# A change to a kernel

A Trainium2 kernel in raw Bass. Each change is traced through the code before it is run; then its result is given, and at the end why.

## The inputs

From the reference program:

~~~python
D_MODEL = 2048
BATCH = 1
SEQ = 512
DEPTH = 1
CTX_LEN = 256
GRID_W = 64
S5_WIDTH = 1024
S5_GROUP = 16
S5_GROUPS = S5_WIDTH // S5_GROUP
S5_STATE = 64
HY_WIDTH = 1024
HY_BANDS = 16
HY_POS_DIM = 1 + 2 * HY_BANDS
HY_HIDDEN = 64
HY_DECAY_TARGET = 1e-2
HY_FAST_PCT = 0.3
HY_SLOW_PCT = 1.5
SHORT_CONV = 3
D_FF = -(-8 * D_MODEL // (3 * 256)) * 256
IN_COLS = S5_WIDTH + 3 * HY_WIDTH + 2 * D_MODEL
N_ADA = 6
EPS = 1e-6
DT_MIN = 1e-3
DT_MAX = 1e-1
kernel_name = "hybrid_s5_hyena_prefix_dit_block"
~~~

The reference program's inputs, by name, type and shape:

~~~text
x: float32 [1, 512, 2048]
c: float32 [1, 2048]
ctx: float32 [1, 256, 2048]
c_ctx: float32 [2048]
w_ada: float32 [1, 2048, 12288]
b_ada: float32 [1, 12288]
norm_mix: float32 [1, 2048]
w_in: float32 [1, 2048, 8192]
s5_a_re: float32 [1, 2, 64, 64]
s5_a_im: float32 [1, 2, 64, 64]
s5_log_dt: float32 [1, 2, 64]
s5_b_re: float32 [1, 2, 64, 64, 16]
s5_b_im: float32 [1, 2, 64, 64, 16]
s5_c_re: float32 [1, 2, 64, 16, 64]
s5_c_im: float32 [1, 2, 64, 16, 64]
s5_d: float32 [1, 1024]
w_glu: float32 [1, 1024, 4096]
hy_conv_w: float32 [1, 3, 3072]
hy_conv_b: float32 [1, 3072]
hy_f1_w: float32 [1, 33, 64]
hy_f1_b: float32 [1, 64]
hy_f1_freq: float32 [1, 64]
hy_f2_w: float32 [1, 64, 64]
hy_f2_b: float32 [1, 64]
hy_f2_freq: float32 [1, 64]
hy_f3_w: float32 [1, 64, 2048]
hy_decay: float32 [1, 2, 1024]
hy_bias: float32 [1, 1024]
w_hy_out: float32 [1, 1024, 2048]
w_out: float32 [1, 2048, 2048]
norm_ffn: float32 [1, 2048]
w_ffn_in: float32 [1, 2048, 11264]
w_ffn_out: float32 [1, 5632, 2048]
norm_f: float32 [2048]
~~~

## The kernel

This version passes the check below. Parts that the changes do not touch are left out, as marked.

~~~python
import math
from contextlib import contextmanager
import numpy as np
import concourse.bass as bass
from concourse import mybir
P = 128
D = 2048
SEQ = 512
CTX = 256
GRID = 64
S5W = 1024
HYW = 1024
STATE = 64
GROUP = 16
HID = 64
BANDS = 16
POSD = 1 + 2 * BANDS
DFF = 5632
EPS = 1e-6
KT = D // P
ST = S5W // P
NPAIR = S5W // 32
NDQ = 2 * NPAIR
CH = 8
NC_CTX = CTX // CH
NC_LAT = SEQ // CH
NCH = NC_CTX + NC_LAT
UNIT = KT * P
QTILES = DFF // P // 4
UNIT2 = QTILES * P
N_ADA = 96
N_ADA0 = 32
U_IN = 0
U_TAB = 64
U_MRG = 68
U_OUT = 100
U_FFN = 116
U_QUARTER = 2 * QTILES + KT
V_NM, V_NF, V_NO, V_C, V_CC, V_BADA = 0, 16, 32, 48, 64, 80
V_CW, V_CB, V_HB, V_D4, V_NEGT, NVEC = 176, 248, 272, 280, 312, 316
F32 = mybir.dt.float32
F32R = mybir.dt.float32r
ALU = mybir.AluOpType
ACT = mybir.ActivationFunctionType
MUL, ADD, SUB = ALU.mult, ALU.add, ALU.subtract
MAGIC = 12582912.0
# ... lines 47 to 49 left out
PI_SAFE = 3.1415925
class Chain:
    def __init__(self, eng, sem):
        self.eng, self.sem, self.base, self.k = eng, sem, 0, 0
    def mark(self, ins):
        ins.then_inc(self.sem, 1)
        self.k += 1
    def wait(self):
        self.eng.wait_ge(self.sem, self.base + self.k)
    def link(self, ins):
        self.mark(ins)
        self.wait()
    @contextmanager
    def loop(self, lo, hi, marks):
        start = self.base + self.k
        with self.eng.Fori(lo, hi) as i:
            self.base, self.k = start + (i - lo) * marks, 0
            yield i
            assert self.k == marks, (self.k, marks)
        self.base, self.k = start + (hi - lo) * marks, 0
def block_kernel(nc, vecs_d, w_as_d, w_am_d, w_ar_d, w_in_d, w_glu_d, w_hy_d, w_out_d, w_fi_d, w_fo_d, x_d, ctx_d,
# ... lines 71 to 74 left out
    def at(name, off_kb, shape, dt=F32):
        return nc.alloc_sbuf_tensor_at(name, shape, dt, offset=base + int(off_kb * kb))
# ... lines 77 to 96 left out
    taps_s = at("taps_sum", 78, [P, 4, HYW])
    x_raw = at("x_raw", 94, [P, KT, SEQ])
    taps_d = at("taps_dif", 126, [P, 4, HYW])
    decay = at("decay", 142, [P, 2 * HYW])
# ... lines 101 to 108 left out
    T = [at(f"tmp{j}", 16 + 2 * j, [P, 512]) for j in range(16)]
# ... lines 110 to 121 left out
    X = at("states", 62, [P, NCH, 2, NDQ])
# ... lines 123 to 126 left out
    BL = [at(f"b_lam{d}", 16 + 2 * d, [P, 2, CH, 32]) for d in range(2)]
    MT = [at(f"m_in{d}", 20 + 2 * d, [P, 4, P]) for d in range(2)]
    prod = [at(f"prod{j}", 24 + 1.25 * j, [P, 2, CH + 1, GROUP]) for j in range(4)]
    CL = [[at(f"c_lam{j}{d}", (30, 16, 198, 110)[j] + 2.5 * d, [P, 2, CH + 1, 32]) for d in range(2)] for j in range(4)]
    BB = [[at(f"b_rep{j}{d}", (35, 37, 115, 46)[j] + d, [P, 2, 4, 32]) for d in range(2)] for j in range(4)]
    TL = [at(f"toeplitz{par}", 39 + 2 * par, [P, 2, CH, 32]) for par in range(2)]
    rec = at("rec", 44, [P, 2, 2, NDQ])
    XR = [at(f"states_back{j}", (43, 43.5, 45, 45.5)[j], [P, 2, NC_LAT]) for j in range(4)]
# ... lines 135 to 162 left out
    ps = [nc.alloc_psum_tensor(f"ps{j}", [P, 512], F32) for j in range(8)]
# ... lines 164 to 168 left out
    f1w = at("f1w", 38, [POSD, HID])
    f2w = at("f2w", 38.5, [HID, HID])
    fpar = at("fpar", 39, [HID, 4])
    pwt = at("pow_b_tmp", 39.5, [P, 2, CH, NPAIR])
    pw = at("pow_tmp", 42, [P, 2, CH + 1, NDQ])
    def sem(name):
        return nc.alloc_semaphore(name)
    s_vec, s_par, s_filt, s_tabf, s_x, s_ctx = (sem(n) for n in
        ("vec_loaded", "s5a_loaded", "filter_loaded", "tabf_loaded", "x_loaded", "ctx_loaded"))
    s_pos = sem("postab_loaded")
    as_in = [sem(f"ada_shift_loaded{j}") for j in range(4)]
    am_in = [sem(f"ada_scale_loaded{j}") for j in range(2)]
    as_used, am_used, ada1_used = sem("ada_shift_used"), sem("ada_scale_used"), sem("ada1_used")
    as_red, am_row, am_ps = sem("shift_reduced"), sem("scale_rows_ready"), sem("scale_psum")
    s_rs, c_mod, cv_, ch_, cl_ = (sem(n) for n in
        ("ctx_rstd_ready", "mod_coef_ready", "hc_ready", "hc_hi_ready", "hc_lo_ready"))
    ada1_in = [sem(f"ada1_loaded{j}") for j in range(2)]
    w_in = [sem(f"w_loaded{j}") for j in range(2)]
    w_hi, w_lo, w_used = sem("w_hi_ready"), sem("w_lo_ready"), sem("w_used")
    dch, ach, pch = sem("dve_chain"), sem("act_chain"), sem("pool_chain")
    s_silu = sem("silu_c_ready")
    acc1_red = sem("ada1_acc_reduced")
    s_h1p, s_h1a, s_h1 = sem("filter_psum"), sem("filter_arg"), sem("filter_sin")
    f3_ps, f3_free, s_win, s_tap = sem("f3_psum"), sem("f3_free"), sem("window_ready"), sem("taps_ready")
    s_absd = sem("decay_abs")
    kf_ps, kf_free = sem("kf_psum"), sem("kf_evac")
    kf_out = [sem(f"kf_stored{j}") for j in range(2)]
    lam_z, lam_s = sem("lam_arg"), sem("lam_sin")
    s_xp, s_xpo, s_sq, s_squ = sem("xp_ready"), sem("xp_stored"), sem("square_ready"), sem("square_used")
    s_var, s_sqrt = sem("var_ready"), sem("sqrt_ready")
    s_ss = sem("sumsq_psum")
    s_cmod, s_hv, s_hh, s_hl = sem("const_ready"), sem("h_ready"), sem("h_hi_ready"), sem("h_lo_ready")
    u_fa, u_fd = sem("u_evac_act"), sem("u_evac_dve")
    hy_free = sem("hy_free")
    g_free = sem("gate_free")
    g_st = [sem(f"gate_stored{j}") for j in range(2)]
    s_bc = sem("s5bc_loaded")
    u4a, u4d = sem("u4_act"), sem("u4_dve")
    bl_rd = [sem(f"blam_ready{d}") for d in range(2)]
    cl_rd = [sem(f"clam_ready{d}") for d in range(2)]
    bl_tr, mt_rd, xs_ps, xs_ev = (sem(n) for n in ("blam_transposed", "m_in_ready", "x_psum", "x_stored"))
    rec_dn = sem("scan_done")
    s_bneg, s_zero = sem("s5b_conjugated"), sem("s5_tables_cleared")
    bb_rd, l_ps, tl_a, tl_d, y_ps, y_ev = (sem(n) for n in
        ("brep_ready", "taps_psum", "toepl_act", "toepl_dve", "y_psum", "y_stored"))
    ych, ycd, gel, ygh, ygl = (sem(n) for n in ("ych_act", "ych_dve", "gelu_ready", "yg_hi_ready", "yg_lo_ready"))
    tab_h, tab_l = sem("tab_hi_ready"), sem("tab_lo_ready")
    ut_ps, ut_h, ut_l = sem("uT_psum"), sem("uT_hi_ready"), sem("uT_lo_ready")
    pq_ps, pq_ev, k_in = sem("spec_psum"), sem("spec_free"), [sem(f"kf_in{j}") for j in range(2)]
    yv, yh, yl = sem("Y_ready"), sem("Y_hi_ready"), sem("Y_lo_ready")
    cv_ps, cv_free, ov, oh, ol = (sem(n) for n in ("conv_psum", "conv_free", "hyo_ready", "hyo_hi_ready", "hyo_lo_ready"))
    gt_in = [sem(f"gates_loaded{j}") for j in range(2)]
    m_sg, m_free, m_sum, m_hi, m_lo = (sem(n) for n in
        ("glu_sigmoid", "merge_free", "merged_ready", "merged_hi_ready", "merged_lo_ready"))
    xa_in = [sem(f"xacc_loaded{j}") for j in range(4)]
    o_free = sem("out_free")
    s_acc = sem("acc_ready")
    s_hm = sem("h_scaled")
    fa_free, ft_rd, fh_rd, fl_rd = (sem(n) for n in
        ("ffn_a_free", "ffn_prod_ready", "ffn_hi_ready", "ffn_lo_ready"))
    fd_free = sem("ffn_out_free")
    o_rd, s_out = sem("out_ready"), sem("out_stored")
    def halves(tensor, ri, idx0, idx1):
        return [tensor[64 * g:64 * g + 64, ri, idx0:idx1, 16 * g:16 * g + 16] for g in range(2)]
    gates_v = gates_d.rearrange("(g m) p t -> g m p t", g=2)
    with nc.Block() as block:
# ... lines 235 to 303 left out
        def _(pool):
# ... lines 305 to 310 left out
            link = chain.link
            tt, ts = pool.tensor_tensor, pool.tensor_scalar
            pool.memset(ones[:, :], 1.0).then_inc(s_cmod, 1)
            for g in range(4):
                pool.dma_start(x_raw[:, 4 * g:4 * g + 4, :], x_d[:, 4 * g:4 * g + 4, :]).then_inc(s_x, 16)
            pool.dma_start(postab[:, :, :], postab_d).then_inc(s_pos, 16)
            pool.dma_start(c_raw[:, :, :], ctx_d).then_inc(s_ctx, 16)
            for g in range(4):
                pool.wait_ge(s_xp, 4 * g + 4)
                pool.dma_start(xp_d[:, 4 * g:4 * g + 4, :], x_raw[:, 4 * g:4 * g + 4, :]).then_inc(s_xpo, 16)
            pool.wait_ge(s_rs, 1)
            for k in range(KT):
                ins = tt(c_raw[:, k, :], c_raw[:, k, :], rs_c[:, :], MUL)
            link(ins)
            for st in range(8):
                f, cs = st // 2, st % 2
                pool.wait_ge(kf_free, st + 1)
                for half in range(2):
                    pool.dma_start(kf_d[f, cs, :, 512 * half:512 * half + 512],
                                   T[12 + 2 * (st % 2) + half][:, :]).then_inc(kf_out[st % 2], 16)
            pool.wait_ge(c_mod, 1)
            for i in range(KT // 2):
                for b in range(2):
                    k = 2 * i + b
                    ts(T[10 + b][:, 0:CTX], c_raw[:, k, :], mul_c[:, k:k + 1], mod_c[:, k:k + 1],
                       MUL, ADD).then_inc(cv_, 1)
                for b in range(2):
                    k = 2 * i + b
                    pool.wait_ge(ch_, k + 1)
                    tt(hc_lo[:, k, :], T[10 + b][:, 0:CTX], hc_hi[:, k, :].bitcast(F32), SUB).then_inc(cl_, 1)
                pool.wait_ge(cl_, 2 * i + 2)
            for e in range(2):
                pool.dma_start(ada1[e][:, :], w_ar_d[e]).then_inc(ada1_in[e], 16)
            with pool.Fori(1, 64) as g:
                for e in range(2):
# ... lines 346 to 350 left out
            pool.wait_ge(s_bc, 32)
            link(ts(s5b[:, :, 1, :], s5b[:, :, 1, :], -1.0, None, MUL))
            pool.sem_inc(s_bneg, 1)
            pool.wait_ge(s_zero, 1)
            def table(q, dst, pows, modes, n, tP, tQ, free, ready):
                tt(tP[:, :, 0:n, :], pows, modes, MUL)
                tt(tQ[:, 0, 0:n, :], pows[:, 0], modes[:, 1], MUL)
                link(tt(tQ[:, 1, 0:n, :], pows[:, 1], modes[:, 0], MUL))
                pool.wait_ge(*free)
                for ri, (src, op) in enumerate(((tP, SUB), (tQ, ADD))):
                    for g, out in enumerate(halves(dst, ri, 0, n)):
                        r = slice(64 * g, 64 * g + 64)
                        ins = tt(out, src[r, 0, 0:n, :], src[r, 1, 0:n, :], op)
                ins.then_inc(ready, 1)
                pool.wait_ge(ready, q + 1)
# ... lines 366 to 392 left out
        def _(act):
            chain = Chain(act, ach)
            def split_hi(n, half, b, cols=UNIT):
                act.wait_ge(w_in[b], 16 * (half + 1))
                act.wait_ge(w_used, n + 1)
                act.activation(hi[b][:, 0:cols], raw[b][:, 0:cols], ACT.Copy).then_inc(w_hi, 1)
# ... lines 399 to 419 left out
            for k in range(2 * KT):
                act.wait_ge(s_squ, k + 1)
                if k < KT:
                    act.wait_ge(s_xp, k + 1)
                    act.activation(sqr[k % 2][:, :], x_raw[:, k, :], ACT.Square).then_inc(s_sq, 1)
                else:
                    if k == KT:
                        act.wait_ge(s_ctx, 16)
# ... lines 428 to 430 left out
                act.activation(T[2][:, 0:w], T[1][:, 0:w], ACT.Sqrt).then_inc(s_sqrt, 1)
            act.wait_ge(s_tap, 4)
            act.wait_ge(am_used, 2 + KT)
            for j in range(4):
                ins = act.activation(row_m[0:2, 512 * j:512 * j + 512], ps[4 + j][0:2, :], ACT.Copy)
            ins.then_inc(am_row, 1)
            for st in range(8):
                act.wait_ge(kf_ps, st + 1)
                if st >= 2:
                    act.wait_ge(kf_out[st % 2], 32 * (st // 2))
                for half in range(2):
                    ins = act.activation(T[12 + 2 * (st % 2) + half][:, :], ps[2 * (st % 2) + half][:, :], ACT.Copy)
                ins.then_inc(kf_free, 1)
            act.wait_ge(c_mod, 1)
            split_hi(0, 0, 0)
            with act.Fori(0, KT // 2) as i:
                for b in range(2):
                    act.wait_ge(s_hv, 2 * i + b + 1)
                    act.activation(h_hi[:, 2 * i + b, :], T[8 + b][:, :], ACT.Copy).then_inc(s_hh, 1)
                    act.wait_ge(cv_, 2 * i + b + 1)
                    act.activation(hc_hi[:, 2 * i + b, :], T[10 + b][:, 0:CTX], ACT.Copy).then_inc(ch_, 1)
            act.wait_ge(s_hl, KT)
            act.wait_ge(cl_, KT)
            for j in range(2):
                act.wait_ge(kf_out[j], 128)
            with act.Fori(0, 4) as i:
                for b in range(2):
                    split_hi(2 * i + b + 1, i + b, 1 - b)
                    act.wait_ge(w_used, 2 + 2 * i + b + 1)
# ... lines 460 to 463 left out
            def gate_tile(i, b):
                act.wait_ge(w_used, 2 + 32 + 2 * i + b + 1)
                act.wait_ge(g_st[b], 16 * i + 16)
                act.activation(gst[b][:, :], ps[b][:, :], ACT.Sigmoid).then_inc(g_free, 1)
                act.wait_ge(g_free, 2 + 2 * i + b + 1)
                act.dma_start(gates_d[2 * i + b], gst[b][:, :]).then_inc(g_st[b], 16)
# ... lines 470 to 485 left out
            with act.Fori(0, NPAIR) as q:
# ... lines 487 to 491 left out
                for d in range(2):
# ... lines 493 to 495 left out
                    if d == 0:
                        act.activation(X[:, :, :, dq], src, ACT.Copy).then_inc(xs_ev, 1)
                    else:
                        act.activation(X[:, 0:NC_CTX, :, dq], src[:, NC_CTX - 1::-1, :], ACT.Copy)
                        act.activation(X[:, NC_CTX:NCH, :, dq], src[:, NCH - 1:NC_CTX - 1:-1, :],
                                       ACT.Copy).then_inc(xs_ev, 1)
            act.wait_ge(rec_dn, 1)
            def replicas(q, j):
                act.wait_ge(l_ps, q + 1)
                act.wait_ge(y_ps, q + 1)
                act.activation(XR[j][:, :, ::-1], X[:, NC_CTX - 1:NCH - 1, :, NPAIR + q].rearrange("p c r -> p r c"),
                               ACT.Copy)
                for d in range(2):
                    ins = act.activation(BB[j][d][:, :, :, :],
                                         bbar[:, NPAIR * d + q, :, :].unsqueeze(2).to_broadcast([P, 2, 4, 32]),
                                         ACT.Copy)
                ins.then_inc(bb_rd, 1)
            def toeplitz(q, par):
                act.wait_ge(l_ps, q + 5)
                for j in range(3):
                    for a in range(2):
                        o7 = 32 * (CH - 1 - 4 * a - j)
                        ins = act.activation(TL[par][32 * j:32 * j + 32, a, :, :].rearrange("p i h -> p (i h)"),
                                             ps[4 + 2 * par][32 * j:32 * j + 32, o7:o7 + 256], ACT.Copy)
                ins.then_inc(tl_a, 1)
# ... lines 521 to 549 left out
            def transposed_u(half):
                for t in range(4):
                    act.wait_ge(ut_ps, 4 * half + t + 1)
                    act.activation(uT_hi[:, t, :], ps[t % 2][:, :], ACT.Copy).then_inc(ut_h, 1)
            def spectrum(half):
                for f in range(4):
                    for c in range(2):
                        act.wait_ge(yv, 8 * half + 2 * f + c + 1)
                        if half and f == 0 and c == 0:
                            act.wait_ge(cv_ps, 4)
                        act.activation(Y_hi[:, c, f, :], ct[2 + c][:, :], ACT.Copy).then_inc(yh, 1)
            def conv_out(half):
                for c in range(4):
                    i = 4 * half + c
                    act.wait_ge(ov, i + 1)
                    act.activation(hyo_hi[:, i, :], ct[1][:, :], ACT.Copy).then_inc(oh, 1)
            act.wait_ge(ygl, 2)
            transposed_u(0)
            spectrum(0)
            act.wait_ge(pq_ps, 4)
            transposed_u(1)
            conv_out(0)
            spectrum(1)
            conv_out(1)
            def merge(n, m, half, mm, last=False):
                split_hi(n + 1, half, 1, 1024)
                act.wait_ge(w_used, n + 3)
                act.activation(S0[mm][:, :], ps[3 * mm + 1][:, :], ACT.Sigmoid).then_inc(m_sg, 1)
                split_hi(n + 2, half + 1, 0)
                act.wait_ge(m_sum, m + 1)
                act.activation(mg_hi[:, m, :], S1[mm][:, :], ACT.Copy).then_inc(m_hi, 1)
            split_hi(U_MRG, U_MRG // 2, 0)
            with act.Fori(0, KT // 2) as i:
                for mm in range(2):
                    merge(U_MRG + 4 * i + 2 * mm, 2 * i + mm, U_MRG // 2 + 2 * i + mm, mm)
            with act.Fori(0, KT // 2) as i:
                for b in range(2):
                    split_hi(U_OUT + 2 * i + b + 1, U_OUT // 2 + i + b, 1 - b)
            def sqrt_and_h(v):
                act.wait_ge(s_var, v + 1)
                act.activation(ct[3][:, :], ct[2][:, :], ACT.Sqrt).then_inc(s_sqrt, 1)
# ... lines 591 to 597 left out
                def pair(i, cols):
                    n, half = n0 + 2 * i, n0 // 2 + i
                    split_hi(n + 1, half, 1)
                    act.wait_ge(w_used, n + 3)
                    act.activation(f_s[:, :], ps[0][:, :], ACT.Silu).then_inc(fa_free, 1)
                    split_hi(n + 2, half + 1, 0, cols)
                    act.wait_ge(ft_rd, g0 + i + 2)
                    act.activation(a_hi[:, i, :], f_t[:, :], ACT.Copy).then_inc(fh_rd, 1)
# ... lines 606 to 617 left out
        def _(dve):
# ... lines 619 to 621 left out
            def split_lo(n, b, cols=UNIT):
                dve.wait_ge(w_hi, n + 1)
                tt(lo[b][:, 0:cols], raw[b][:, 0:cols], hi[b][:, 0:cols].bitcast(F32), SUB).then_inc(w_lo, 1)
            def reduce_angle(dst, k, src, shift):
                link(ts(k, src, 1.0 / (2 * math.pi), shift / (2 * math.pi), MUL, ADD))
                link(ts(k, k, MAGIC, MAGIC, ADD, SUB))
                link(stt(dst, k, -TWO_PI_1, src, MUL, ADD))
                link(stt(dst, k, -TWO_PI_2, dst, MUL, ADD))
                link(stt(dst, k, -TWO_PI_3, dst, MUL, ADD))
                link(ts(dst, dst, shift, PI_SAFE, ADD, ALU.min))
                return ts(dst, dst, -PI_SAFE, None, ALU.max)
            def rstd(v, sums, a, b, c, out, w):
                dve.wait_ge(s_ss, v + 1)
                link(ts(a, sums, 1.0 / D, EPS, MUL, ADD))
                dve.reciprocal(b, a).then_inc(s_var, 1)
                dve.wait_ge(s_sqrt, v + 1)
                link(tt(b, c, c, MUL))
                link(tt(b, b, a, MUL))
                link(ts(b, b, -0.5, 1.5, MUL, ADD))
                link(tt(out, b, c, MUL))
            a_re, a_im = s5a[:, 0, :], s5a[:, 1, :]
            L = [lt[:, j, :] for j in range(13)]
# ... lines 644 to 651 left out
            dve.tensor_copy(lam_rr[:, 1, :], lam_rr[:, 0, :])
            ts(lam_ii[:, 0, :], lam_ii[:, 1, :], -1.0, None, MUL)
            ts(L[9], lam_rr[:, 0, :], -1.0, None, ADD)
            tt(L[10], a_re, a_re, MUL)
            link(tt(L[11], a_im, a_im, MUL))
# ... lines 657 to 666 left out
            link(tt(L[7], L[2], L[10], MUL))
            link(ts(L[6], L[7], -1.0, None, MUL))
            dve.memset(pw[:, 0, 0, :], 1.0)
            dve.memset(pw[:, 1, 0, :], 0.0)
# ... lines 671 to 677 left out
            for d in range(2):
                cols = slice(NPAIR * d, NPAIR * d + NPAIR)
                dve.tensor_copy(pow_c[:, :, :, cols], pw[:, :, :, cols] if d == 0 else pw[:, :, ::-1, cols])
                if d == 0:
                    src, swp = pw[:, :, CH - 1::-1, cols], pw[:, ::-1, CH - 1::-1, cols]
                else:
                    src, swp = pw[:, :, 0:CH, cols], pw[:, ::-1, 0:CH, cols]
                for ri in range(2):
# ... lines 686 to 689 left out
                link(tt(pow_b[:, :, :, cols], pow_b[:, :, :, cols], pwt[:, :, :, :], ADD))
                link(ts(pow_b[:, 1, :, cols], pow_b[:, 1, :, cols], -1.0, None, MUL))
            for ri in range(2):
                dve.tensor_copy(lam8[:, 0, ri, :], pw[:, 0, CH, :])
                ts(lam8[:, 1, ri, :], pw[:, 1, CH, :], (-1.0, 1.0)[ri], None, MUL)
            dve.wait_ge(s_filt, 96)
            for layer in range(2):
                dve.wait_ge(s_h1p, layer + 1)
                link(ts(fh[1][:, :], ps[0][0:HID, :], fpar[:, 2 * layer:2 * layer + 1],
                        fpar[:, 2 * layer + 1:2 * layer + 2], ADD, MUL))
                k = T[4][0:HID, :]
                reduce_angle(fh[0][:, :], k, fh[1][:, :], 0.0).then_inc(s_h1a, 1)
            link(ts(T[5][:, :], decay[:, 0:512], -1.0, None, MUL))
            for c in range(4):
                if c:
                    link(ts(T[5][:, :], decay[:, 512 * c:512 * c + 512], -1.0, None, MUL))
                link(tt(decay[:, 512 * c:512 * c + 512], decay[:, 512 * c:512 * c + 512], T[5][:, :], ALU.max))
            dve.sem_inc(s_absd, 1)
            dve.wait_ge(s_pos, 16)
            for k in range(KT):
                if k % 4 == 0:
                    dve.wait_ge(s_x, 64) if k == 0 else None
                xk = x_raw[:, k, :].rearrange("p (r c) -> p r c", c=GRID)
                if k < 8:
                    pos = postab[:, k, 0:8].unsqueeze(2).to_broadcast([P, 8, GRID])
                else:
                    pos = postab[:, k - 8, 8:8 + GRID].unsqueeze(1).to_broadcast([P, 8, GRID])
                tt(xk, xk, pos, ADD).then_inc(s_xp, 1)
            for t in range(4):
                dve.wait_ge(f3_ps, t + 1)
                dve.wait_ge(s_win, 4 * t + 4)
                for c in range(4):
                    ins = tt(T[4 + c][:, :], ps[c][:, :], T[4 + c][:, :], MUL)
                if t == 0:
                    link(ins)
                    for c in range(2, 4):
# ... lines 726 to 732 left out
            def shift_rows(half, i):
                for j in range(4):
                    n = KT * half + 4 * i + j
                    dve.wait_ge(as_in[j], 16 * (4 * half + i + 1))
                    dve.wait_ge(as_used, 4 + n)
                    for v in range(2):
                        ins = stt(acc_s[half][:, v, :], ada_s[j][:, :], silu_c[:, bass.ds(4 * i + j, 1), v],
                                  acc_s[half][:, v, :], MUL, ADD)
                    ins.then_inc(as_used, 1)
            dve.wait_ge(s_tap, 4)
            for a in acc_s:
                ins = dve.memset(a[:, :, :], 0.0)
            link(ins)
            dve.wait_ge(s_silu, 1)
            shift_rows(0, 0)
            shift_rows(0, 1)
            rstd(0, ps[2][:, :], T[0][:, :], T[1][:, :], T[2][:, :], T[3][:, :], SEQ)
            rstd(1, ps[3][:, 0:CTX], T[0][:, 0:CTX], T[1][:, 0:CTX], T[2][:, 0:CTX], rs_c[:, :], CTX)
            dve.sem_inc(s_rs, 1)
            with dve.Fori(2, 4) as i:
                shift_rows(0, i)
            dve.wait_ge(s_xpo, 64)
            for k in range(KT):
                ins = tt(x_raw[:, k, :], x_raw[:, k, :], T[3][:, :], MUL)
            link(ins)
            with dve.Fori(0, 4) as i:
                shift_rows(1, i)
            dve.wait_ge(am_ps, 1)
            dve.wait_ge(as_red, 2)
            for v, (mod, mul) in enumerate(((mod_x, mul_x), (mod_c, mul_c))):
                for bank in range(2):
                    cols = slice(KT * bank, KT * bank + KT)
                    src = ps[5 - bank][:, 0:2 * KT].rearrange("p (m s) -> p m s", s=2)[:, :, v]
                    ins = tt(mod[:, cols], src, vecs[:, V_BADA + KT * bank:V_BADA + KT * bank + KT], ADD)
                link(ins)
                ins = stt(mul[:, :], mod[:, KT:2 * KT], 1.0, vecs[:, V_NM:V_NM + KT], ADD, MUL)
            ins.then_inc(c_mod, 1)
            dve.wait_ge(c_mod, 1)
            def first_h(lo_i, hi_i):
                with dve.Fori(lo_i, hi_i) as i:
                    for b in range(2):
                        k = 2 * i + b
                        ts(T[8 + b][:, :], x_raw[:, k, :], mul_x[:, bass.ds(k, 1)], mod_x[:, bass.ds(k, 1)],
                           MUL, ADD).then_inc(s_hv, 1)
                    for b in range(2):
                        k = 2 * i + b
                        dve.wait_ge(s_hh, k + 1)
                        tt(h_lo[:, k, :], T[8 + b][:, :], h_hi[:, k, :].bitcast(F32), SUB).then_inc(s_hl, 1)
                    dve.wait_ge(s_hl, 2 * i + 2)
            first_h(0, 2)
            split_lo(0, 0)
            first_h(2, KT // 2)
            def modulated(src, rs, tmp, mul, mod, shift0, done, dst_hi, dst_lo):
                with dve.Fori(0, KT // 2) as i:
# ... lines 787 to 789 left out
                    for b in range(2):
                        k = 2 * i + b
                        dve.wait_ge(s_hm, k + 1)
                        ts(tmp[b], tmp[b], mod[:, bass.ds(shift0 + k, 1)], None, ADD).then_inc(s_hv, 1)
                    for b in range(2):
                        k = 2 * i + b
# ... lines 796 to 798 left out
            def ada_rows(g, k0):
                for e in range(2):
                    dve.wait_ge(ada1_used, 16 * g + k0 + e + 1)
                    dve.wait_ge(ada1_in[e], 16 * (8 * g + 1) + 8 * k0)
                    stt(acc1[:, :], ada1[e][:, :], silu_c[:, bass.ds(k0 + e, 1), 0], acc1[:, :], MUL, ADD
                        ).then_inc(ada1_used, 1)
# ... lines 805 to 811 left out
            for part in range(3):
                dve.wait_ge(acc1_red, part + 1)
                link(dve.memset(acc1[:, :], 0.0))
                with chain.loop(0, 4, (4, 6, 4)[part]) as i:
                    for b in range(2):
# ... lines 817 to 828 left out
                        if part == 1:
                            dve.wait_ge(hy_free, 2 + t + 1)
                            link(tt(uh[:, c, :], uh[:, c, :], zx1[:, :], MUL))
            def gate_units(g, last):
                dve.wait_ge(acc1_red, g + 4)
                link(dve.memset(acc1[:, :], 0.0))
                for j in range(8):
                    if not (last and j == 7):
                        split_lo(32 + 8 * g + j + 1, 1 - j % 2)
                    ada_rows(4 + g, 2 * j)
            with chain.loop(0, 3, 1) as g:
                gate_units(g, False)
            gate_units(3, True)
            dve.wait_ge(acc1_red, 8)
# ... lines 843 to 858 left out
            for d in range(2):
                cols = slice(NPAIR * d, NPAIR * d + NPAIR)
                f = [pow_b[:, ri, CH - 1 if d == 0 else 0, cols].unsqueeze(2).to_broadcast([P, NPAIR, GROUP])
                     for ri in range(2)]
                m = [s5b[:, cols, ri, :] for ri in range(2)]
# ... lines 864 to 875 left out
            def table(q, dst, pows, modes, n, tP, tQ, free, ready):
                tt(tP[:, :, 0:n, :], pows, modes, MUL)
                tt(tQ[:, 0, 0:n, :], pows[:, 0], modes[:, 1], MUL)
                link(tt(tQ[:, 1, 0:n, :], pows[:, 1], modes[:, 0], MUL))
                dve.wait_ge(*free)
                for ri, (src, op) in enumerate(((tP, SUB), (tQ, ADD))):
                    for g, out in enumerate(halves(dst, ri, 0, n)):
                        r = slice(64 * g, 64 * g + 64)
                        ins = tt(out, src[r, 0, 0:n, :], src[r, 1, 0:n, :], op)
                ins.then_inc(ready, 1)
                dve.wait_ge(ready, q + 1)
            with chain.loop(0, NPAIR, 1) as q:
                table(q, BL[0], pow_b[:, :, :, q].unsqueeze(3).to_broadcast([P, 2, CH, GROUP]),
                      s5b[:, q, :, :].unsqueeze(2).to_broadcast([P, 2, CH, GROUP]), CH, prod[0], prod[1],
                      (bl_tr, 2 * q + 1), bl_rd[0])
            dve.wait_ge(xs_ev, NDQ + 2)
            SCAN = 5
            with chain.loop(0, (NCH - 1) // SCAN, 3 * SCAN) as r:
                for step in range(SCAN):
                    s = SCAN * r + step + 1
                    link(tt(rec[:, :, :, :], X[:, s - 1, :, :].unsqueeze(1).to_broadcast([P, 2, 2, NDQ]),
                            lam8[:, :, :, :], MUL))
                    link(tt(X[:, s, :, :], X[:, s, :, :], rec[:, 0, :, :], ADD))
                    link(tt(X[:, s, :, :], X[:, s, :, :], rec[:, 1, ::-1, :], ADD))
            for j in range(1, 4):
                for d in range(2):
                    ins = dve.memset(CL[j][d][:, :, :, :], 0.0)
            ins.then_inc(rec_dn, 1)
            dve.wait_ge(rec_dn, 1)
            def readout_matrix(q, j):
                table(q, CL[j][0], pow_c[:, :, :, q].unsqueeze(3).to_broadcast([P, 2, CH + 1, GROUP]),
                      s5c[:, q, :, :].unsqueeze(2).to_broadcast([P, 2, CH + 1, GROUP]), CH + 1, prod[0], prod[1],
                      (y_ps, q + 1), cl_rd[0])
            def toeplitz(q, par):
                dve.wait_ge(l_ps, q + 5)
                for a in range(2):
                    o7 = 32 * (CH - 1 - 4 * a - 3)
                    ins = dve.tensor_copy(TL[par][96:128, a, :, :].rearrange("p i h -> p (i h)"),
                                          ps[4 + 2 * par][96:128, o7:o7 + 256])
                ins.then_inc(tl_d, 1)
            def outputs(q, par):
                dve.wait_ge(y_ps, q + 5)
                yq = U4[:, q, CTX // 4:].rearrange("p (c a) -> p c a", a=2)
                src = ps[5 + 2 * par][:, 0:2 * NC_LAT].rearrange("p (a c) -> p c a", a=2)
                stt(yq, yq, vecs[:, bass.ds(V_D4 + q, 1)], src, MUL, ADD).then_inc(y_ev, 1)
# ... lines 921 to 923 left out
            def step(q, j, tables):
                if tables:
                    readout_matrix(q + 3, (j + 3) % 4)
                toeplitz(q + 1, (j + 1) % 2)
                outputs(q, j % 2)
# ... lines 929 to 948 left out
            def transposed_u(half):
                for t in range(4):
                    dve.wait_ge(ut_h, 4 * half + t + 1)
                    tt(uT_lo[:, t, :], ps[t % 2][:, :], uT_hi[:, t, :].bitcast(F32), SUB).then_inc(ut_l, 1)
            def spectrum(half):
                for f in range(4):
                    n = 4 * half + f
                    dve.wait_ge(pq_ps, n + 1)
                    dve.wait_ge(k_in[f % 2], 16 * (n // 2 + 1))
                    if half and f == 0:
                        dve.wait_ge(ol, 4)
                    A, B = (kfr[f % 2][:, s, :] for s in range(2))
                    pp, pq = (ps[2 + 2 * (f % 2) + s][:, :] for s in range(2))
                    tt(ct[0][:, :], A, pp, MUL)
                    link(tt(ct[1][:, :], B, pq, MUL))
                    link(tt(ct[2][:, :], ct[0][:, :], ct[1][:, :], SUB))
                    dve.sem_inc(yv, 1)
                    tt(ct[0][:, :], A, pq, MUL)
                    ins = tt(ct[1][:, :], B, pp, MUL)
                    ins.then_inc(pq_ev, 1)
                    dve.wait_ge(pq_ev, n + 1)
                    tt(ct[3][:, :], ct[0][:, :], ct[1][:, :], ADD).then_inc(yv, 1)
                    for c in range(2):
                        dve.wait_ge(yh, 8 * half + 2 * f + c + 1)
                        tt(Y_lo[:, c, f, :], ct[2 + c][:, :], Y_hi[:, c, f, :].bitcast(F32), SUB).then_inc(yl, 1)
            def conv_out(half):
                for c in range(4):
                    i = 4 * half + c
                    dve.wait_ge(cv_ps, i + 1)
                    stt(ct[0][:, :], uh[:, i, :], vecs[:, V_HB + i:V_HB + i + 1], ps[6 + i % 2][:, :],
                        MUL, ADD).then_inc(cv_free, 1)
                    dve.wait_ge(cv_free, i + 1)
                    tt(ct[1][:, :], ct[0][:, :], x0z[:, i, :], MUL).then_inc(ov, 1)
                    dve.wait_ge(oh, i + 1)
                    tt(hyo_lo[:, i, :], ct[1][:, :], hyo_hi[:, i, :].bitcast(F32), SUB).then_inc(ol, 1)
# ... lines 984 to 1009 left out
            def add_square(m):
                link(tt(ct[1][:, :], xacc[:, m, :], xacc[:, m, :], MUL))
                link(tt(ct[0][:, :], ct[0][:, :], ct[1][:, :], ADD))
# ... lines 1013 to 1024 left out
            for q in range(4):
                n0, g0 = U_FFN + U_QUARTER * q, QTILES * q
                def pair(i, cols):
                    n = n0 + 2 * i
                    split_lo(n + 1, 1)
                    split_lo(n + 2, 0, cols)
                    dve.wait_ge(w_used, 2 + n + 2)
                    dve.wait_ge(fa_free, 1 + g0 + i + 1)
                    tt(f_t[:, :], f_s[:, :], ps[1][:, :], MUL).then_inc(ft_rd, 1)
                    dve.wait_ge(fh_rd, g0 + i + 1)
                    tt(a_lo[:, i, :], f_t[:, :], a_hi[:, i, :].bitcast(F32), SUB).then_inc(fl_rd, 1)
                    dve.wait_ge(fl_rd, g0 + i + 1)
# ... lines 1037 to 1042 left out
                def down(m, b, cols):
                    if cols:
                        split_lo(n1 + m + 1, 1 - b, cols)
                    dve.wait_ge(w_used, 2 + n1 + m + 1)
                    ins = stt(xacc[:, m, :], ps[2 + b][:, :], mod_x[:, bass.ds(5 * KT + m, 1)], xacc[:, m, :], MUL, ADD)
                    link(ins)
                    dve.sem_inc(fd_free, 1)
                    if q == 3:
                        add_square(m)
                with chain.loop(0, KT // 2 - 1, 6 if q == 3 else 2) as i:
                    for b in range(2):
                        down(2 * i + b, b, UNIT2)
                down(KT - 2, 0, UNIT2)
                down(KT - 1, 1, UNIT if q < 3 else 0)
            dve.sem_inc(s_acc, 1)
            rstd(3, ps[4][:, :], ct[1][:, :], ct[2][:, :], ct[3][:, :], ct[0][:, :], SEQ)
# ... lines 1059 to 1061 left out
        def _(pe):
            mm = pe.matmul
            def product(out, wh, wl, xh, xl, nk, first=True, last=True):
                for k in range(nk):
                    mm(out, wh(k), xh(k), start=first and k == 0, stop=False)
                    mm(out, wh(k), xl(k), start=False, stop=False)
                    ins = mm(out, wl(k), xh(k), start=False, stop=last and k == nk - 1)
                return ins
            def w_tile(t, k0=0):
                return lambda k: t[:, (k0 + k) * P:(k0 + k + 1) * P]
            def x_tile(t):
                return lambda k: t[:, k, :]
            pe.wait_ge(s_cmod, 1)
            pe.wait_ge(s_silu, 1)
            def scale_row(k):
                pe.wait_ge(am_in[k % 2], 16 * (k // 2 + 1))
                for j in range(4):
                    ins = mm(ps[4 + j][0:2, :], silu_c[:, k, :], ada_m[k % 2][:, 512 * j:512 * j + 512],
                             start=k == 0, stop=k == KT - 1)
                ins.then_inc(am_used, 1)
# ... lines 1082 to 1098 left out
            for k in range(2 * KT):
                pe.wait_ge(s_sq, k + 1)
                dst, w = (ps[2], SEQ) if k < KT else (ps[3], CTX)
                ins = mm(dst[:, 0:w], ones[:, :], sqr[k % 2][:, 0:w], start=k % KT == 0, stop=k % KT == KT - 1)
                ins.then_inc(s_squ, 1)
                if k % 4 == 3 and k // 4 < 6:
                    scale_row(10 + k // 4)
                if k % KT == KT - 1:
                    pe.wait_ge(s_squ, 2 + k + 1)
                    pe.sem_inc(s_ss, 1)
            def spectrum_of_filter(st):
                f, cs = st // 2, st % 2
                if st >= 2:
                    pe.wait_ge(kf_free, st - 1)
                for half in range(2):
                    for t in range(4):
                        ins = mm(ps[2 * (st % 2) + half][:, :], tab_f[:, cs, t, P * f:P * f + P],
                                 (taps_s, taps_d)[cs][:, t, 512 * half:512 * half + 512], start=t == 0, stop=t == 3)
                ins.then_inc(kf_ps, 1)
            def reduce_shift(half):
                pe.wait_ge(as_used, 4 + KT * (half + 1))
                for j in range(8):
                    for v in range(2):
                        ins = mm(ps[5][:, 2 * (8 * half + j) + v:2 * (8 * half + j) + v + 1],
                                 acc_s[half][:, v, P * j:P * j + P], ones[:, 0:1], start=True, stop=True)
                ins.then_inc(as_red, 1)
# ... lines 1125 to 1131 left out
                ins = mm(ps[4][:, 2 * j:2 * j + 2], row_m[0:2, P * j:P * j + P], ident[0:2, 0:2], start=True, stop=True)
            ins.then_inc(am_ps, 1)
            for st in range(2, 8):
                spectrum_of_filter(st)
                if st == 5:
                    reduce_shift(0)
            reduce_shift(1)
            def ada_columns(g):
                pe.wait_ge(ada1_used, 16 * (g + 1) + 1)
                for j in range(8):
                    ins = mm(ps[7][:, bass.ds(8 * g + j, 1)], acc1[:, P * j:P * j + P], ones[:, 0:1],
                             start=True, stop=True)
                ins.then_inc(acc1_red, 1)
            pe.wait_ge(kf_free, 8)
            def u_unit(n, b, first):
                pe.wait_ge(w_lo, n + 1)
                pe.wait_ge(u_fa, n + 1)
                pe.wait_ge(u_fd, n + 1)
                for k in range(KT):
                    if first:
                        pe.wait_ge(s_hl, k + 1)
                        pe.wait_ge(cl_, k + 1)
                    wh, wl = w_tile(hi[b])(k), w_tile(lo[b])(k)
                    for j, (w, xt, ct_) in enumerate(((wh, h_hi, hc_hi), (wh, h_lo, hc_lo), (wl, h_hi, hc_hi))):
                        s0, s1 = k == 0 and j == 0, k == KT - 1 and j == 2
                        mm(ps[b][:, :], w, xt[:, k, :], start=s0, stop=s1)
                        ins = mm(ps[2 + b][:, 0:CTX], w, ct_[:, k, :], start=s0, stop=s1)
                ins.then_inc(w_used, 1)
            u_unit(0, 0, True)
            u_unit(1, 1, False)
            with pe.Fori(1, 4) as i:
                for b in range(2):
                    u_unit(2 * i + b, b, False)
            pe.wait_ge(u_fa, 10)
            def unit(n, b, free):
                pe.wait_ge(w_lo, n + 1)
                pe.wait_ge(*free)
                ins = product(ps[b][:, :], w_tile(hi[b]), w_tile(lo[b]), x_tile(h_hi), x_tile(h_lo), KT)
                ins.then_inc(w_used, 1)
            for part in range(3):
                ada_columns(part)
                with pe.Fori(0, 4) as i:
                    for b in range(2):
                        t = 8 * part + 2 * i + b
                        unit(8 + t, b, (hy_free, t + 1))
            pe.wait_ge(hy_free, 26)
            with pe.Fori(0, 4) as g:
# ... lines 1179 to 1218 left out
            def chunk_outputs(q, j):
# ... lines 1220 to 1223 left out
                for a in range(2):
                    out = ps[5 + 2 * par][:, NC_LAT * a:NC_LAT * a + NC_LAT]
                    for ri in range(2):
                        mm(out, C[0][:, ri, 4 * a + 1:4 * a + 5, :].rearrange("p m h -> p (m h)"),
                           X[:, NC_CTX - 1:NCH - 1, ri, q], start=ri == 0, stop=False)
                        mm(out, C[1][:, ri, 4 * a:4 * a + 4, :].rearrange("p m h -> p (m h)"),
                           XR[j][:, ri, :], start=False, stop=False)
                    for ai in range(2):
                        ins = mm(out, TL[par][:, ai, 4 * a:4 * a + 4, :].rearrange("p m h -> p (m h)"),
                                 U4[:, q, CTX // 4 + ai::2], start=False, stop=ai == 1)
                ins.then_inc(y_ps, 1)
            taps(0, 0)
# ... lines 1236 to 1244 left out
            def transpose_u(half):
                for t in range(4):
                    n = 4 * half + t
                    if n >= 2:
                        pe.wait_ge(ut_l, n - 1)
                    for c in range(4):
                        ins = pe.transpose(ps[t % 2][:, P * c:P * c + P], uh[:, 4 * half + c, P * t:P * t + P], ident[:, :])
                    ins.then_inc(ut_ps, 1)
            def spectrum(half):
                for f in range(4):
                    n = 4 * half + f
                    if n >= 2:
                        pe.wait_ge(pq_ev, n - 1)
                    for s in range(2):
                        ins = product(ps[2 + 2 * (f % 2) + s][:, :], lambda t: tf_hi[:, s, t, P * f:P * f + P],
                                      lambda t: tf_lo[:, s, t, P * f:P * f + P], x_tile(uT_hi), x_tile(uT_lo), 4)
                    ins.then_inc(pq_ps, 1)
            def inverse(half):
                for c in range(4):
                    i = 4 * half + c
                    if i >= 2:
                        pe.wait_ge(cv_free, i - 1)
                    pe.wait_ge(yl, 8 * half + 8)
                    for s in range(2):
                        ins = product(ps[6 + i % 2][:, :], lambda f: Y_hi[:, s, f, P * c:P * c + P],
                                      lambda f: Y_lo[:, s, f, P * c:P * c + P], lambda f: tg_hi[:, s, f, :],
                                      lambda f: tg_lo[:, s, f, :], 4, first=s == 0, last=s == 1)
                    ins.then_inc(cv_ps, 1)
            transpose_u(0)
# ... lines 1274 to 1307 left out
            def first_unit():
                pe.wait_ge(w_lo, U_FFN + 1)
                pe.wait_ge(fa_free, 1)
                for k in range(KT):
                    pe.wait_ge(s_hl, KT + k + 1)
                    wh, wl = w_tile(hi[0])(k), w_tile(lo[0])(k)
                    mm(ps[0][:, :], wh, h2_hi[:, k, :], start=k == 0, stop=False)
                    mm(ps[0][:, :], wh, h2_lo[:, k, :], start=False, stop=False)
                    ins = mm(ps[0][:, :], wl, h2_hi[:, k, :], start=False, stop=k == KT - 1)
                ins.then_inc(w_used, 1)
            def second_unit():
                pe.wait_ge(w_lo, U_FFN + 2)
                pe.wait_ge(ft_rd, 1)
                ins = product(ps[1][:, :], w_tile(hi[1]), w_tile(lo[1]), x_tile(h2_hi), x_tile(h2_lo), KT)
                ins.then_inc(w_used, 1)
            first_unit()
            second_unit()
            for q in range(4):
                n0, g0 = U_FFN + U_QUARTER * q, QTILES * q
                with pe.Fori(1 if q == 0 else 0, QTILES) as i:
                    for b, free in enumerate((fa_free, ft_rd)):
                        n = n0 + 2 * i + b
# ... lines 1330 to 1344 left out
def tables():
    f32 = np.float32
    quarter = D // 4
    omega = (f32(10000.0) ** (-np.arange(quarter, dtype=f32) / f32(quarter))).astype(f32)
    rows = (np.arange(SEQ // GRID, dtype=f32)[None, :] * omega[:, None]).astype(f32)
    cols = (np.arange(GRID, dtype=f32)[None, :] * omega[:, None]).astype(f32)
    pos_r = np.concatenate([np.sin(rows), np.cos(rows)]).reshape(8, P, SEQ // GRID)
    pos_c = np.concatenate([np.sin(cols), np.cos(cols)]).reshape(8, P, GRID)
# ... lines 1353 to 1356 left out
    bands = np.linspace(1e-4, BANDS - 1, BANDS).astype(f32)
    ang = (w[:, None] * bands).astype(f32)
    feats = np.concatenate([t[:, None], np.cos(ang), -np.sin(ang)], axis=1).astype(f32)
    negt = np.ascontiguousarray((-t).reshape(4, P).T)
    theta = np.pi * (2 * np.arange(SEQ) + 1)[:, None] * np.arange(SEQ)[None, :] / (2 * SEQ)
    cos, sin = np.cos(theta), np.sin(theta)
    def tiled(m):
        return m.reshape(4, P, SEQ).transpose(1, 0, 2).reshape(P, 4 * SEQ)
    tabs = np.stack([tiled(cos.T), tiled(sin.T), tiled(cos / SEQ), tiled(sin / SEQ)]).astype(f32)
    return postab, np.ascontiguousarray(feats.T), negt, tabs, np.eye(P, dtype=f32)
def kernel(**inputs):
# ... lines 1368 to 1372 left out
    def units(w):
        r, c = w.shape
        return cont(w.reshape(r // P, P, c // P, P).transpose(2, 1, 0, 3).reshape(c // P, P, r))
    def by_channel(v):
        return v.reshape(-1, P).T
# ... lines 1378 to 1388 left out
    d4 = np.tile(a["s5_d"][0].reshape(NPAIR, 32).T, (4, 1))
# ... lines 1390 to 1393 left out
    def poles(v):
        return v.reshape(2, NPAIR, 2, STATE).transpose(2, 3, 0, 1).reshape(P, NDQ)
    log_dt = np.broadcast_to(a["s5_log_dt"][0][:, :, None], (2, 2 * NPAIR, STATE))
    s5a = cont(np.stack([poles(a["s5_a_re"][0]), poles(a["s5_a_im"][0]), poles(log_dt)], axis=1))
    def modes(re, im, perm):
        v = np.stack([re, im]).transpose(perm)
        v = v.reshape(2, 2, NPAIR, 2, STATE, GROUP).transpose(3, 4, 1, 2, 0, 5)
        return cont(v.reshape(P, NDQ, 2, GROUP))
# ... lines 1402 to 1416 left out
    }
    nc = bacc.Bacc("TRN2", target_bir_lowering=False, num_devices=1)
    arrays, args = {}, []
    for name, v in data.items():
        arrays[f"in_{name}"] = v
        args.append(nc.dram_tensor(f"in_{name}", v.shape, F32, kind="ExternalInput").ap())
    args.append(nc.dram_tensor("out", (KT, P, SEQ), F32, kind="ExternalOutput").ap())
    args.append(nc.dram_tensor("xp", (P, KT, SEQ), F32, kind="Internal").ap())
    args.append(nc.dram_tensor("gates", (2 * KT, P, SEQ), F32, kind="Internal").ap())
    args.append(nc.dram_tensor("kf", (4, 2, P, HYW), F32, kind="Internal").ap())
# ... lines 1427 to 1430 left out
~~~

## The check

Each version is built for the chip and then run in the instruction-level simulator with its race detector on. The run must end, and the outputs must be finite and agree with the reference within bounds. A version can fail by a data race, a semaphore race, a deadlock, NaN or inf, wrong values, a read of memory that it has not written, or a refusal by the build. The simulator fills memory that was never written with NaN and refuses most reads of bytes that still belong to an earlier tile.

## Change 1, to the kernel above

~~~diff
--- before.py
+++ after.py
@@ -25,6 +25,7 @@
 NC_CTX = CTX // CH
 NC_LAT = SEQ // CH
 NCH = NC_CTX + NC_LAT
+SCAN = 5
 UNIT = KT * P
 QTILES = DFF // P // 4
 UNIT2 = QTILES * P
@@ -180,6 +181,7 @@
     am_in = [sem(f"ada_scale_loaded{j}") for j in range(2)]
     as_used, am_used, ada1_used = sem("ada_shift_used"), sem("ada_scale_used"), sem("ada1_used")
     as_red, am_row, am_ps = sem("shift_reduced"), sem("scale_rows_ready"), sem("scale_psum")
+    s_xn = sem("x_normed")
     s_rs, c_mod, cv_, ch_, cl_ = (sem(n) for n in
         ("ctx_rstd_ready", "mod_coef_ready", "hc_ready", "hc_hi_ready", "hc_lo_ready"))
     ada1_in = [sem(f"ada1_loaded{j}") for j in range(2)]
@@ -212,7 +214,6 @@
     bb_rd, l_ps, tl_a, tl_d, y_ps, y_ev = (sem(n) for n in
         ("brep_ready", "taps_psum", "toepl_act", "toepl_dve", "y_psum", "y_stored"))
     ych, ycd, gel, ygh, ygl = (sem(n) for n in ("ych_act", "ych_dve", "gelu_ready", "yg_hi_ready", "yg_lo_ready"))
-    tab_h, tab_l = sem("tab_hi_ready"), sem("tab_lo_ready")
     ut_ps, ut_h, ut_l = sem("uT_psum"), sem("uT_hi_ready"), sem("uT_lo_ready")
     pq_ps, pq_ev, k_in = sem("spec_psum"), sem("spec_free"), [sem(f"kf_in{j}") for j in range(2)]
     yv, yh, yl = sem("Y_ready"), sem("Y_hi_ready"), sem("Y_lo_ready")
@@ -322,12 +323,18 @@
             for k in range(KT):
                 ins = tt(c_raw[:, k, :], c_raw[:, k, :], rs_c[:, :], MUL)
             link(ins)
+            pool.wait_ge(s_xpo, 64)
             for st in range(8):
                 f, cs = st // 2, st % 2
                 pool.wait_ge(kf_free, st + 1)
                 for half in range(2):
                     pool.dma_start(kf_d[f, cs, :, 512 * half:512 * half + 512],
                                    T[12 + 2 * (st % 2) + half][:, :]).then_inc(kf_out[st % 2], 16)
+                for k in range(4 * st, 4 * st + 4):
+                    if k < KT:
+                        ins = tt(x_raw[:, k, :], x_raw[:, k, :], T[3][:, :], MUL)
+                    if k == KT - 1:
+                        ins.then_inc(s_xn, 1)
             pool.wait_ge(c_mod, 1)
             for i in range(KT // 2):
                 for b in range(2):
@@ -442,6 +449,7 @@
                     ins = act.activation(T[12 + 2 * (st % 2) + half][:, :], ps[2 * (st % 2) + half][:, :], ACT.Copy)
                 ins.then_inc(kf_free, 1)
             act.wait_ge(c_mod, 1)
+            act.wait_ge(s_xn, 1)
             split_hi(0, 0, 0)
             with act.Fori(0, KT // 2) as i:
                 for b in range(2):
@@ -571,7 +579,7 @@
             conv_out(0)
             spectrum(1)
             conv_out(1)
-            def merge(n, m, half, mm, last=False):
+            def merge(n, m, half, mm):
                 split_hi(n + 1, half, 1, 1024)
                 act.wait_ge(w_used, n + 3)
                 act.activation(S0[mm][:, :], ps[3 * mm + 1][:, :], ACT.Sigmoid).then_inc(m_sg, 1)
@@ -706,9 +714,8 @@
                 link(tt(decay[:, 512 * c:512 * c + 512], decay[:, 512 * c:512 * c + 512], T[5][:, :], ALU.max))
             dve.sem_inc(s_absd, 1)
             dve.wait_ge(s_pos, 16)
+            dve.wait_ge(s_x, 64)
             for k in range(KT):
-                if k % 4 == 0:
-                    dve.wait_ge(s_x, 64) if k == 0 else None
                 xk = x_raw[:, k, :].rearrange("p (r c) -> p r c", c=GRID)
                 if k < 8:
                     pos = postab[:, k, 0:8].unsqueeze(2).to_broadcast([P, 8, GRID])
@@ -751,10 +758,6 @@
             dve.sem_inc(s_rs, 1)
             with dve.Fori(2, 4) as i:
                 shift_rows(0, i)
-            dve.wait_ge(s_xpo, 64)
-            for k in range(KT):
-                ins = tt(x_raw[:, k, :], x_raw[:, k, :], T[3][:, :], MUL)
-            link(ins)
             with dve.Fori(0, 4) as i:
                 shift_rows(1, i)
             dve.wait_ge(am_ps, 1)
@@ -768,6 +771,7 @@
                 ins = stt(mul[:, :], mod[:, KT:2 * KT], 1.0, vecs[:, V_NM:V_NM + KT], ADD, MUL)
             ins.then_inc(c_mod, 1)
             dve.wait_ge(c_mod, 1)
+            dve.wait_ge(s_xn, 1)
             def first_h(lo_i, hi_i):
                 with dve.Fori(lo_i, hi_i) as i:
                     for b in range(2):
@@ -889,7 +893,6 @@
                       s5b[:, q, :, :].unsqueeze(2).to_broadcast([P, 2, CH, GROUP]), CH, prod[0], prod[1],
                       (bl_tr, 2 * q + 1), bl_rd[0])
             dve.wait_ge(xs_ev, NDQ + 2)
-            SCAN = 5
             with chain.loop(0, (NCH - 1) // SCAN, 3 * SCAN) as r:
                 for step in range(SCAN):
                     s = SCAN * r + step + 1
@@ -1143,7 +1146,7 @@
                              start=True, stop=True)
                 ins.then_inc(acc1_red, 1)
             pe.wait_ge(kf_free, 8)
-            def u_unit(n, b, first):
+            def u_unit(n, b, first=False):
                 pe.wait_ge(w_lo, n + 1)
                 pe.wait_ge(u_fa, n + 1)
                 pe.wait_ge(u_fd, n + 1)
@@ -1158,10 +1161,10 @@
                         ins = mm(ps[2 + b][:, 0:CTX], w, ct_[:, k, :], start=s0, stop=s1)
                 ins.then_inc(w_used, 1)
             u_unit(0, 0, True)
-            u_unit(1, 1, False)
+            u_unit(1, 1)
             with pe.Fori(1, 4) as i:
                 for b in range(2):
-                    u_unit(2 * i + b, b, False)
+                    u_unit(2 * i + b, b)
             pe.wait_ge(u_fa, 10)
             def unit(n, b, free):
                 pe.wait_ge(w_lo, n + 1)
~~~

### Trace

1. Hunks in order.
 - Module constant `SCAN = 5` is added.
 - Semaphore `s_xn` is added.
 - Semaphores `tab_h, tab_l` are removed.
 - Pool: a wait `s_xpo >= 64` is added, and 16 in-place multiplies of `x_raw` (94 to 126 KB) by `T[3]` (22 to 24 KB) are placed inside the kf store loop; the last increments `s_xn`.
 - Act: a wait on `s_xn` before `split_hi(0, 0, 0)`.
 - `merge` loses its parameter `last`.
 - DVE: the wait on `s_x` moves before its loop.
 - DVE: `wait_ge(s_xpo, 64)`, 16 multiplies and one `link` are removed.
 - DVE: a wait on `s_xn` before `first_h`.
 - DVE: the local `SCAN` is removed.
 - PE: `u_unit` gets the default `first=False`.

2. Constants and signatures. `(NCH - 1) // SCAN` is 95 // 5 = 19 trips, covering s = 1 to 95, as before. The two printed calls of `merge` inside its Fori pass four arguments and no `last`. `u_unit(0, 0, True)` keeps its flag and the others get False. No index changes.

3. Removed semaphores. Is `tab_h` or `tab_l` still named somewhere? No printed line waits on or increments either. Parts of the Act, DVE, PE and sync bodies are left out, so a remaining use there cannot be excluded. The printed lines show none.

4. The `s_x` wait. Formerly `k % 4 == 0` led to a wait only at k = 0, with value 64. Four DMAs of 16 make 64. The new line waits for 64 once before k = 0, so the meaning is the same.

5. Pool loop by hand. At st = 0, Pool waits `kf_free >= 1`, issues two stores from T[12], T[13], then multiplies k = 0 to 3. At st = 1 it does k = 4 to 7, at st = 2 k = 8 to 11, and at st = 3 k = 12 to 15. There `k == KT - 1` holds once and `ins` is the multiply of k = 15, so `s_xn` becomes 1. For st = 4 to 7 the range is 16 to 31 and both conditions are false. `s_xn` has one increment, and both waits ask for 1, so no other increment can meet them.

6. Legality. `tt` on Pool has float32 SBUF operands of [128, 512] and no PSUM operand; the multiply of `c_raw` has float32 SBUF operands and no PSUM operand too. The instruction is elementwise, so each Q7 core works on its own 16 partitions. Consecutive k touch different slices, and no core needs partitions written by another core.

7. Is `T[3]` written before Pool reads it? `rstd(0, ...)` has `out = T[3]` and ends in `link(tt(out, b, c, MUL))`, which waits for completion. `rstd(1, ...)` then uses T[0], T[1], T[2] and `rs_c`. After it comes `dve.sem_inc(s_rs, 1)`. The increment is a sequencer instruction, and the Trainium skill's PSUM page warns that a sequencer increment does not imply completion. Here each preceding `link` has waited for its own instruction, so the increment comes after both results. Pool runs `pool.wait_ge(s_rs, 1)` before everything in the hunk. Closed.

8. Are the earlier accesses of `x_raw` finished? Besides the loads, which DVE waits for with `s_x` before its adds, three kinds exist.
 - The position adds by DVE each increment `s_xp`; Pool waited for 4, 8, 12 and 16 before its xp stores, so all 16 adds are complete.
 - The DMA reads into `xp_d`: four increments of 16 on `s_xpo`. The new `pool.wait_ge(s_xpo, 64)` is the full count, and no partial value is relied on. It stands before the first multiply.
 - The Square reads by Act increment `s_sq`. PE waits for `s_sq >= k + 1`, increments `s_squ`, waits, and increments `s_ss`; `rstd` waits for `s_ss >= v + 1`, then `s_rs` follows. At k = 15, PE has seen `s_sq >= 16`, hence all x squares are done before Pool writes.

9. Who reads `x_raw` afterwards? `first_h` reads `x_raw[:, k, :]` on DVE. Before it stands `dve.wait_ge(s_xn, 1)`. Does the completion of multiply 15 cover 0 to 14? The skill's GPSIMD page says an instruction completes when all eight cores are done, and a core starts instruction N+1 only after its share of N. So all cores have finished all 15 earlier multiplies. Closed.

10. Who may overwrite `T[3]` while Pool reads it? The window now extends beyond the old place, across `shift_rows(1, ...)`, `am_ps` and `c_mod`.
 - Act writes `T[12..15]` for kf, and `row_m`, whose address is left out. `row_m` is written after `am_used` reaches 2 + KT, an event that no removed DVE line gated, so it was already not held behind the old multiplies.
 - DVE `shift_rows` writes `acc_s`, zeroed before `rstd`; the half-0 sums are live across the write of `T[3]`. The `acc_s[1]` zeros must also survive that write, so neither can share bytes with it. The `ada_s` loads of later columns run ahead under `as_used`, the first of them across the write of `T[3]`, so they cannot share bytes with it either; those that wait for `shift_rows(1, ...)` were held by the old multiplies of `T[3]`.
 - `hi[0]` is written by Act after `c_mod`. Its address is left out and could lie on `T[3]`. Formerly `c_mod` covered this read; now `act.wait_ge(s_xn, 1)` does, before `split_hi(0, 0, 0)`.
 - `lo`, `h_lo` and T[8], T[9] are written by DVE after its `s_xn` wait. `h_hi` follows `s_hv`, after the same wait. `hc_hi` follows `cv_`, incremented by Pool after its multiplies. `hc_lo` is written by Pool itself, after its wait on `ch_`, which Act increments only after its wait on `cv_`.
 - The weight and table loads of the sync queue are left out. A load there ordered only by `c_mod` and aimed at `T[3]` would now race; no printed line shows one.

11. The removed DVE wait on `s_xpo`. Does a later DVE writer rely on it? Any later DVE write to the 94 to 126 KB region must follow `dve.wait_ge(s_xn, 1)`, and Pool had waited for `s_xpo` before that increment. The order is kept transitively. Between the removed block and `s_xn`, DVE writes only `acc_s`, `mod` and `mul`.

12. The removed `link`. `dch` gets one increment fewer, and `Chain.k` is one lower with it, so every later wait stays consistent. Did the link also protect `shift_rows(1, 0)`? Its n = 16 waits for `as_used >= 20`, and every unit waits for the previous count, so its own accumulator hazard is closed. The preceding memsets were linked before `rstd`.

13. Can the new waits form a cycle? `s_xn` needs `kf_free >= 4` and `s_xpo`. `kf_free` 4 needs Act at st = 3, which needs `kf_ps >= 4` and `kf_out[1] >= 32`; that comes from Pool's two stores of st = 1, issued before the multiplies of st = 1. PE spectra of st 2 and 3 wait for `kf_free` 1 and 2. `reduce_shift(0)` comes only after st = 5 and needs `as_used` 20, which DVE supplies before `c_mod` without `s_xn`. At st = 6, Act needs `kf_out[0] >= 96`, from the stores of st 0, 2 and 4; no store waits on DVE's or Act's `s_xn` wait. `c_mod` needs `am_ps` and `as_red >= 2`, neither of which needs `s_xn`. Act waits on `s_xn` after its whole kf loop. No cycle.

14. Values. The same product `x_raw * T[3]` in float32 is formed once per k, so the result stays the same up to the engine's arithmetic.

15. Weighing. The riskiest new access is Pool's late read of `T[3]` together with its writes to `x_raw`. The lines `pool.wait_ge(s_rs, 1)`, `pool.wait_ge(s_xpo, 64)` and both `wait_ge(s_xn, 1)` close it on the printed lines. The remaining doubt lies in the hidden sync loads and in a hidden use of `tab_h`. The forecast is a pass.

Verdict before the run: it passes the check (chance of passing: 85 in 100).

### Result

The version passed the check.

## Why change 1 passed

A near version failed with a data race:

~~~text
RaceCondition: Single-core race (core 0)
WRITE(w_hi0_51) without proper synchronization with prior op READ(tmp3_89) which is Pool instruction #56, but this WRITE is only synchronized with Pool instructions through #32.
Prior Instruction I-717 :  PL TensorTensor out=[dt.float32@x_raw_69_set+7680:[[8192, 128], [1, 512]]] in=[dt.float32@x_raw_69_set+7680:[[8192, 128], [1, 512]], dt.float32@tmp3_89_set:[[512, 128], [1, 512]]] op=AluOpType.mult  update:S[x_normed]++1
[cut]
~~~

From that version to this one:

~~~diff
--- before.py
+++ after.py
@@ -450,4 +450,5 @@
                 ins.then_inc(kf_free, 1)
             act.wait_ge(c_mod, 1)
+            act.wait_ge(s_xn, 1)
             split_hi(0, 0, 0)
             with act.Fori(0, KT // 2) as i:
~~~

The most fragile place is the reuse of the bytes of `T[3]`. Pool now forms `tt(x_raw[:, k, :], x_raw[:, k, :], T[3][:, :], MUL)`, while Act's `split_hi` writes `hi[0]`. In the old kernel DVE made this read before it incremented `c_mod`, so Act's `act.wait_ge(c_mod, 1)` covered it. After the move, `c_mod` no longer implies that Pool has finished.

`act.wait_ge(s_xn, 1)` before `split_hi(0, 0, 0)` restores the order. The near version lacks only that line. Its message names a write of `w_hi0_51` against a read of `tmp3_89` by I-717. That instruction is the multiply at offset 7680 = 15 * 512, hence k = 15, the one that updates `x_normed`. The write was ordered after Pool only through #32, while the read is #56. The write is likely the one in `split_hi(0, 0, 0)`.

DVE's own `dve.wait_ge(s_xn, 1)` orders `first_h` after the multiplies, and `pool.wait_ge(s_xpo, 64)` keeps them behind the xp stores. The deciding rule, that a write must wait for the completion of the last read of the same bytes on another engine, comes from the message. The GPSIMD page adds that an instruction completes only when all eight cores are done. The near version on a chip: not run.

The trace in hindsight. The forecast was right. Step 10 decided it: it named `hi[0]` on `T[3]` as possible and closed it with `act.wait_ge(s_xn, 1)`. The address of `hi[0]` is left out, so this was a guess, which the near version's message confirms.

Step 2 is false in "The two printed calls of `merge`": one call is printed, and `for mm in range(2)` traces it twice; its four arguments are as stated.

The counts in steps 5, 8, 12 and 13 hold when recounted. Steps 3 and 10 rested on left-out lines for `tab_h` and for the sync queue's loads. The pass settles both for the build and the race detector, not for a chip.

To carry over. When a read moves to another engine, find each later writer of those bytes, aliases included, that was ordered only by the old engine's semaphore. Check that each such writer now waits for the new reader's completion.
